# Two-layer transformer trunk: differential attention, latent attention and squared-ReLU MLPs

A Trainium2 kernel in Tile, and a series of changes to it. Each change is traced through the code, then its result is given.

The kernel takes 512 tokens of width 1024 through a differential-attention layer and a latent-attention layer, each followed by a squared-ReLU MLP, and ends with a final norm. Most matmul operands are split into a high and a low `F32R` part, and `mm3` or `mm2` sums most of their products in PSUM banks of the tags `acc`, `s`, `tr` and `o`. Python generators interleave the work: `Filler` issues projection matmuls, `Weave` steps attention tasks tick by tick, and `Later` releases follow-up steps after a given amount of matmul time. Most activations share the `big` slots, weights pass through `raw`, `wh` and `wl`, and constants, the residual `res` and the `key_rests` pairs stay in the `const` pool. The tile framework derives all semaphores from the order in which the code accesses each tile.

## The inputs

The reference program's inputs, by name, type and shape:

~~~text
x: float32 [1, 512, 1024]
attn_norm_g: float32 [2, 1024]
w_qkv_a: float32 [1, 1024, 3072]
lambda_q1: float32 [1, 64]
lambda_k1: float32 [1, 64]
lambda_q2: float32 [1, 64]
lambda_k2: float32 [1, 64]
subln_g: float32 [1, 128]
w_o_a: float32 [1, 1024, 1024]
kv_in_norm_g: float32 [1024]
w_dkv: float32 [1024, 320]
kv_norm_g: float32 [256]
w_ukv: float32 [256, 2048]
w_dq: float32 [1, 1024, 384]
q_norm_g: float32 [1, 384]
w_uq: float32 [1, 384, 1536]
w_o_b: float32 [1, 1024, 1024]
mlp_norm_g: float32 [2, 1024]
w_up: float32 [2, 1024, 4096]
w_down: float32 [2, 4096, 1024]
final_norm_g: float32 [1024]
~~~

## The kernel

This version passes the check below.

~~~python
import math
from contextlib import ExitStack
import numpy as np
import concourse.bass as bass
import concourse.tile as tile
from concourse import mybir
from concourse._compat import with_exitstack
F32 = mybir.dt.float32
F32R = mybir.dt.float32r
AF = mybir.ActivationFunctionType
ALU = mybir.AluOpType
P = 128
T = 512
NT = T // P
D = 1024
KD = D // P
DFF = 4096
NH = 8
HD = 64
EPS = 1e-6
SUBLN_EPS = 1e-5
LAMBDA_INIT = 0.8 - 0.6 * math.exp(-0.3 * 0)
SCALE_A = HD ** -0.5
SCALE_B = (128 + 64) ** -0.5
MASKED = -1e30
KEY_RESTS = 4
G_ATTN_A, G_ATTN_B, G_MLP_A, G_MLP_B, G_KVIN, G_KV, G_Q, G_SUB = 0, 8, 16, 24, 32, 40, 42, 45
G_ROWS = 46
class Engines:
    class Ordered:
        def __init__(self, owner, engine):
            self.owner, self.engine = owner, engine
        def __getattr__(self, name):
            op = getattr(self.engine, name)
            if name == "dma_start" or not self.owner.kept:
                return op
            def call(*args, **kw):
                return self.owner.tc.keep_in_program_order(op(*args, **kw))
            return call
    def __init__(self, tc):
        self.tc, self.kept = tc, False
        self.sync = tc.nc.sync
        self.vector, self.scalar, self.tensor, self.gpsimd = (
            self.Ordered(self, e) for e in (tc.nc.vector, tc.nc.scalar, tc.nc.tensor, tc.nc.gpsimd))
class Weights:
    RAW, DEPTH = 4, 3
    def __init__(self, nc, pool, size):
        self.nc, self.pool, self.size = nc, pool, size
        self.specs, self.raws, self.parts = [], [], []
        self.taken = self.split = 0
        self.eng = nc.vector
    def add(self, name, shape, loads, beside=False, outs=None, eng=None):
        self.specs.append((name, shape, loads, beside, outs, eng or self.eng))
        return len(self.specs) - 1
    def tile(self, dt, name, tag, shape, bufs):
        n = shape[1] * shape[2]
        assert n <= self.size, (name, shape)
        t = self.pool.tile([P, self.size], dt, name=name, tag=tag, bufs=bufs)
        return t[:, :n].rearrange("p (a b) -> p a b", b=shape[2])
    def load(self, upto):
        while len(self.raws) < min(upto, len(self.specs)):
            name, shape, loads, *_ = self.specs[len(self.raws)]
            raw = self.tile(F32, name + "r", "raw", shape, self.RAW)
            for to, src in loads:
                self.nc.sync.dma_start(raw[to], src)
            self.raws.append(raw)
    def prep_h(self, upto):
        while len(self.parts) < min(upto, len(self.specs)):
            n = len(self.parts)
            self.load(n + 1)
            name, shape, _, beside, outs, eng = self.specs[n]
            h = self.tile(F32R, name + "h", "wh", (P, shape[1], shape[2] * (2 if beside else 1)), self.DEPTH)
            l = h if beside else self.tile(F32R, name + "l", "wl", shape, self.DEPTH)
            for d, v in outs or [(lambda t: t[:, :, :shape[2]], lambda t: t)]:
                self.nc.scalar.copy(d(h), v(self.raws[n]))
            self.parts.append((h, l))
    def prep(self, upto):
        self.prep_h(upto)
        while self.split < min(upto, len(self.specs)):
            n = self.split
            name, shape, _, beside, outs, eng = self.specs[n]
            h, l = self.parts[n]
            to = l[:, :, shape[2]:] if beside else l
            for d, v in outs or [(lambda t: t[:, :, :shape[2]], lambda t: t)]:
                eng.tensor_sub(d(to), v(self.raws[n]), d(h).bitcast(F32))
            self.raws[n] = None
            self.split += 1
            self.load(n + 1 + self.RAW)
    def get(self, n):
        assert n == self.taken, (n, self.taken, self.specs[n][0])
        self.taken += 1
        self.prep(n + 1)
        got, self.parts[n] = self.parts[n], None
        return got
    def ahead(self):
        self.prep(self.taken + 1)
class Filler:
    def __init__(self, jobs):
        self.gen = self.chain(jobs)
        self.left = sum(c for c, _ in jobs)
        self.debt = 0.0
    @staticmethod
    def chain(jobs):
        for _, job in jobs:
            yield from job()
    def pull(self, us):
        self.debt += us
        while self.debt > 0:
            c = next(self.gen, None)
            if c is None:
                self.left = self.debt = 0.0
                return
            self.debt -= c
            self.left -= c
    def drain(self):
        self.pull(1e9)
class Later:
    def __init__(self):
        self.now, self.count, self.due = 0.0, 0, []
    def add(self, us, fn):
        self.count += 1
        self.due.append((self.now + us, self.count, fn))
        self.due.sort(key=lambda d: d[:2])
    def spent(self, us):
        self.now += us
        while self.due and self.due[0][0] <= self.now:
            self.due.pop(0)[2]()
    def flush(self):
        while self.due:
            self.due.pop(0)[2]()
class Weave:
    def __init__(self, later):
        self.active, self.later, self.fill = [], later, None
    def tick(self, share, fill):
        n = max(1, len(self.active))
        for t in list(self.active):
            if next(t, StopIteration) is StopIteration:
                self.active.remove(t)
            else:
                fill.pull(share / n)
        if not self.active:
            fill.pull(share)
    def run(self, tasks, per, fill, marks):
        total, n = fill.left, 0
        self.fill = fill
        while n < len(tasks) * per or self.active:
            if n % per == 0 and n < len(tasks) * per:
                self.active.insert(0, tasks[n // per])
            (n0, us0), (n1, us1) = next(((p, q) for p, q in zip(marks, marks[1:]) if n < q[0]), (marks[-1],) * 2)
            target = us1 if n1 == n0 else us0 + (us1 - us0) * (n + 1 - n0) / (n1 - n0)
            self.tick(max(0.0, target - (total - fill.left)), fill)
            n += 1
        fill.drain()
    def need(self, there):
        while not there():
            if self.fill.left > 0:
                self.fill.pull(3 * PASS * 512)
            else:
                self.later.flush()
def side(jobs, task, every):
    fill = Filler(jobs)
    while next(task, StopIteration) is not StopIteration:
        fill.pull(every)
    fill.drain()
ALL = slice(None)
UNIT = 1152
PASS = 0.000422
POOL, DVE = (lambda nc: nc.gpsimd), (lambda nc: nc.vector)
SPACE = 0.5
OUT_US = (2.3, 2.6)
ROPE_US = (7, 9.0)
AT_TABLES = 3.5
AT_B = (6.5, 10.0)
AT_U = (19.0, 22.0)
AT_C = (29.0, 30.5)
ROPE_E = (POOL, POOL)
W_E = POOL
FIRST_E = (DVE, DVE, DVE, POOL, DVE, POOL)
FIRST_BE = (DVE, DVE, DVE, POOL)
LAT_E = (DVE, DVE)
KV_TAGS = ("tr", "s")
V0_TAGS = ("o", "s")
QR_TAG = "tr"
OP_TAGS = ("acc", "s", "acc", "s", "acc")
FIRST_A, FIRST_B = 8.0, 6.0
LAG_A = (2, 1, 2, 2)
LAG_B = (1, 1, 2, 2)
LAG_N = (2, 2, 4, 1)
MARKS_A = ((0, 8.0), (56, 104.0), (76, 128.0))
MARKS_B = ((0, 3.0), (24, 22.5), (36, 36.2), (48, 38.0), (70, 54.0))
ORDER_A = (1, 2, 4, 3, 9, 5, 10, 6, 11, 7)
@with_exitstack
def trunk(ctx: ExitStack, tc: tile.TileContext, io: dict, out: bass.AP):
    nc = Engines(tc)
    PSUM = bass.MemoryType.PSUM
    const = ctx.enter_context(tc.tile_pool(name="const", bufs=1))
    wp = ctx.enter_context(tc.tile_pool(name="wp", bufs=1))
    ap = ctx.enter_context(tc.tile_pool(name="ap", bufs=1))
    ps = ctx.enter_context(tc.tile_pool(name="ps", bufs=1, space=PSUM))
    NBIG = 43
    BANKS = {"acc": 3, "s": 2, "tr": 2, "o": 1}
    def big(name, dt=F32):
        return ap.tile([P, T], dt, name=name, tag="big", bufs=NBIG)
    def small(name, n=8):
        return ap.tile([P, n], F32, name=name, tag="small", bufs=48)
    def bank(name, tag):
        return ps.tile([P, T], F32, name=name, tag=tag, bufs=BANKS[tag])
    def xs_set(name):
        t = [[ap.tile([P, 4, T], F32R, name=f"{name}{n}{m}", tag="xs", bufs=4) for m in "hl"] for n in range(2)]
        return t, [tuple(t[c // 4][m][:, c % 4, :] for m in range(2)) for c in range(KD)]
    W = Weights(nc, wp, UNIT)
    later = Later()
    weave = Weave(later)
    def w_view(w, c0, n, k0, nk):
        return w.rearrange("(k p) m -> p k m", p=P)[:, k0:k0 + nk, c0:c0 + n]
    def w_unit(w, c0, n, k0, nk, name, **kw):
        return W.add(name, (P, nk, n), [((ALL,), w_view(w, c0, n, k0, nk))], **kw)
    def w_units(w, c0, n, name, k0=0, nk=KD, step=4):
        return [(w_unit(w, c0, n, k, min(step, k0 + nk - k), f"{name}_{k}"), k - k0, min(step, k0 + nk - k))
                for k in range(k0, k0 + nk, step)]
    def rsqrt_cols(dst, ms, eps, scale=None):
        n = ms.shape[1]
        e = small("rs_e", n)
        if scale is None:
            nc.vector.tensor_scalar_add(e, ms, eps)
        else:
            nc.vector.tensor_scalar(e, ms, scale, eps, op0=ALU.mult, op1=ALU.add)
        nc.gpsimd.tensor_tensor(dst, e, mhalf.to_broadcast([P, n]), op=ALU.pow)
    def transposes(dst, src_of, n=NT):
        for i in range(n):
            nc.tensor.transpose(dst[:, i * P:(i + 1) * P], src_of(i), ident)
    def row_wide(cols, name):
        wide = big(name + "_w")
        nc.vector.tensor_copy(wide.rearrange("p (i q) -> p i q", q=P),
                              cols.unsqueeze(2).to_broadcast([P, NT, P]))
        return wide
    def row_ps(wide, name):
        dst = bank(name + "_ps", "tr")
        transposes(dst, lambda i: wide[:, i * P:(i + 1) * P])
        return dst
    def split_into(h, l, src, scale=None):
        if scale is None:
            nc.scalar.copy(h, src)
            nc.vector.tensor_sub(l, src, h.bitcast(F32))
        else:
            nc.scalar.activation(h, src, AF.Copy, scale=scale)
            nc.vector.scalar_tensor_tensor(l, src, scale, h.bitcast(F32), op0=ALU.mult, op1=ALU.subtract)
    def split(src, name, scale=None, tiles=None):
        h, l = tiles or (big(name + "h", F32R), big(name + "l", F32R))
        split_into(h, l, src, scale)
        return h, l
    def mm3(dst, a, b, start, stop):
        (ah, al), (bh, bl) = a, b
        nc.tensor.matmul(dst, ah, bh, start=start, stop=False)
        nc.tensor.matmul(dst, ah, bl, start=False, stop=False)
        nc.tensor.matmul(dst, al, bh, start=False, stop=stop)
        us = 3 * PASS * max(256, dst.shape[-1])
        later.spent(us)
        return us
    def sub(pair, *idx):
        return tuple(t[idx] for t in pair)
    def square_sum(src, accum, first, eng=POOL):
        if first:
            nc.scalar.activation(accum, src, AF.Square)
        else:
            sq = big("sq")
            nc.scalar.activation(sq, src, AF.Square)
            eng(nc).tensor_add(accum, accum, sq)
    def col_sums(src, dst, name):
        d = bank(name + "ps", "tr")
        for i in range(NT):
            nc.tensor.matmul(d[:, 2 * i:2 * i + 2], src[:, i * P:(i + 1) * P], ones[:, 0:2].bitcast(F32),
                             start=True, stop=True)
        nc.vector.tensor_copy(dst, d[:, 0:2 * NT:2])
    def project(units, xs, name, done, n_m=2):
        nk = sum(n for _, _, n in units)
        def job():
            dsts = [bank(f"{name}_{m}", "acc") for m in range(n_m)]
            for u, k0, n in units:
                w = W.get(u)
                for m in range(n_m):
                    for k in range(n):
                        yield mm3(dsts[m], sub(w, ALL, k, slice(m * P, (m + 1) * P)), xs[k0 + k],
                                  k0 + k == 0, k0 + k == nk - 1)
                        if m == k == 0:
                            W.ahead()
                    if k0 + n == nk:
                        done(m, dsts[m])
        return nk * n_m * 3 * PASS * T, job
    def values(units, wsel, xs, nk, rcol, got, name, tags=("acc", "acc")):
        def job(ws=None):
            if ws is None:
                ws = [(W.get(u), k0, n) for u, k0, n in units]
            for pr in range(2):
                vh, vl = big(f"{name}vh{pr}", F32R), big(f"{name}vl{pr}", F32R)
                dst = bank(f"{name}vps{pr}", tags[pr])
                for ii in range(2):
                    tok = slice((2 * pr + ii) * P, (2 * pr + ii + 1) * P)
                    for w, k0, n in ws:
                        for k in range(n):
                            yield mm3(dst[:, ii * 256:(ii + 1) * 256], sub(xs[k0 + k], ALL, tok),
                                      wsel(w, k), k0 + k == 0, k0 + k == nk - 1)
                for ii in range(2):
                    def part(ii=ii, dst=dst, vh=vh, vl=vl, pr=pr):
                        cols = slice(ii * 256, (ii + 1) * 256)
                        split_into(vh[:, cols], vl[:, cols], dst[:, cols],
                                   None if rcol is None else rcol[:, 2 * pr + ii:2 * pr + ii + 1])
                    later.add(ii * SPACE, part)
                later.add(SPACE, lambda vh=vh, vl=vl: got.append((vh, vl)))
                W.ahead()
        return nk * NT * 3 * PASS * 256, job
    def v_of(got):
        return lambda hh: lambda j: sub(got[j // 2], ALL, slice((j % 2) * 256 + hh * P, (j % 2) * 256 + (hh + 1) * P))
    def out_proj(w, heads, h0, n, finish, name, tags=("acc",)):
        step = 2
        units = [w_unit(w, m * P, step * P, h0, n, f"{name}w{h0}{m}") for m in range(0, KD, step)]
        def job():
            for at, u in enumerate(units):
                wu = W.get(u)
                for m in range(step):
                    c = step * at + m
                    dst = bank(f"{name}{h0}{c}", tags[c % len(tags)])
                    for k in range(n):
                        yield mm3(dst, sub(wu, ALL, k, slice(m * P, (m + 1) * P)), heads[h0 + k], k == 0, k == n - 1)
                        if m == k == 0:
                            W.ahead()
                    nc.vector.tensor_add(res[:, c, :], dst, res[:, c, :])
                    if finish is not None:
                        finish(c)
        return n * KD * 3 * PASS * T, job
    HALVES = (slice(0, HD), slice(HD, P))
    key_heads, keys_read = [], set()
    key_rests = [[const.tile([P, T], F32R, name=f"krest{n}{c}") for c in range(2)] for n in range(KEY_RESTS)]
    for pair in key_rests:
        for c in range(2):
            nc.gpsimd.memset(pair[c][HALVES[1 - c], :].bitcast(F32), 0.0)
    def stack_q(t, name):
        got = [big(f"{name}s{c}", F32R) for c in range(2)]
        def step(c):
            own, other, s = HALVES[c], HALVES[1 - c], got[c]
            nc.scalar.copy(s[own, :], t[own, :])
            nc.vector.tensor_sub(s[other, :], t[own, :], s[own, :].bitcast(F32))
        return got, [lambda: step(0), lambda: step(1)]
    def stack_k(t, name):
        at, old = len(key_heads), key_heads[-len(key_rests):]
        assert at < len(key_rests) or old[0] in keys_read, "the slot's last keys are still to be read"
        got = [[big(f"{name}d{c}", F32R) for c in range(2)], key_rests[at % len(key_rests)]]
        key_heads.append(int(name[1:]))
        def step(c):
            own, other = HALVES[c], HALVES[1 - c]
            s, rest = got[0][c], got[1][c]
            nc.scalar.copy(s[own, :], t[own, :])
            nc.scalar.copy(s[other, :], t[own, :])
            nc.vector.tensor_sub(rest[own, :], t[own, :], s[own, :].bitcast(F32))
        return got, [lambda: step(0), lambda: step(1)]
    def plain(t, name):
        h, l = big(name + "h", F32R), big(name + "l", F32R)
        return (h, l), [lambda: split_into(h, l, t)]
    def mm2(dst, q, k, rest, tok, n, start):
        nc.tensor.matmul(dst, q[:, tok], k[:, :n], start=start, stop=False)
        nc.tensor.matmul(dst, q[:, tok], rest[:, :n], start=False, stop=True)
        later.spent(2 * PASS * max(256, n))
    def rope(src, tabs, got, name, parts=plain):
        cosr, sinr = tabs
        t, sw = big(name + "t"), big(name + "sw")
        def swap(b):
            o = (b ^ 1) * 32
            nc.scalar.copy(sw[b * 32:(b + 1) * 32, :], src[o:o + 32, :])
        def turn():
            ROPE_E[0](nc).tensor_mul(sw, sw, sinr)
        for b in range(4):
            later.add(b * SPACE, lambda b=b: swap(b))
        later.add(SPACE, lambda: nc.vector.tensor_mul(t, src, cosr))
        later.add(4 * SPACE, turn)
        later.add(ROPE_US[0], lambda: ROPE_E[1](nc).tensor_add(t, t, sw))
        def done():
            pair, steps = parts(t, name)
            for n, step in enumerate(steps + [lambda: got.append(pair)]):
                later.add(min(n, len(steps) - 1) * SPACE, step)
        later.add(ROPE_US[1], done)
    def tables(rb, name):
        cosr, sinr = big(name + "c"), big(name + "s")
        nc.vector.tensor_mul(cosr, cos0, rb)
        nc.vector.tensor_mul(sinr, sin0, rb)
        return cosr, sinr
    def wait(ticks):
        for _ in range(ticks):
            yield
    def softmax_parts(s, i, scale, total, name):
        n = P * (i + 1)
        st = small(name + "st", 1)
        sm = big(name + "sm")
        nc.vector.tensor_tensor_reduce(
            sm[:, :n], s[:, :n], mask[:, T - n:], -scale, 3e38, ALU.add, ALU.min, st)
        nc.scalar.activation(sm[:, :n], sm[:, :n], AF.Exp, bias=st, scale=-1.0, accum_out=total)
        return sm
    class Head:
        def __init__(self, name, at, quarter, hh):
            self.name, self.at, self.quarter, self.hh = name, at, quarter, hh
            self.o = self.a = None
    def attend(hd, a, i, lag):
        name, gq, ii = hd.name, i // 2, i % 2
        if ii == 0:
            hd.a = [ap.tile([P, 4, 2 * P], F32R, name=f"{name}at{n}{gq}", tag=f"at{n}", bufs=2) for n in "hl"]
        ath, atl = hd.a
        tr = bank(f"{name}tr{i}", "tr")
        transposes(tr, lambda j: a[:, j * P:(j + 1) * P], i + 1)
        cols = (ALL, slice(0, i + 1), slice(ii * P, (ii + 1) * P))
        src = tr[:, :(i + 1) * P].rearrange("p (j q) -> p j q", q=P)
        nc.scalar.copy(ath[cols], src)
        nc.vector.tensor_sub(atl[cols], src, ath[cols].bitcast(F32))
        if ii == 0:
            return
        yield from wait(lag)
        if gq == 0:
            hd.o = bank(name + "o", "o")
        weave.need(lambda: len(hd.quarter.v) == 2)
        vs = hd.quarter.vs(hd.hh)
        for j in range(i + 1):
            lo = P if j == i else 0
            mm3(hd.o[:, gq * 2 * P + lo:(gq + 1) * 2 * P], vs(j), (ath[:, j, lo:], atl[:, j, lo:]), j == 0, j == i)
    def task_a(hd, i, heads):
        name, n, tok = hd.name, P * (i + 1), slice(i * P, (i + 1) * P)
        qt = hd.quarter
        weave.need(lambda: len(qt.qs) > hd.hh and len(qt.ks) > hd.hh)
        q, k = qt.qs[hd.hh], qt.ks[hd.hh]
        if i == 0:
            hd.z = small(name + "z", 4)
        z0, z1 = hd.z[:, i:i + 1], small(name + "z1", 1)
        got = []
        for c in range(2):
            s = bank(f"{name}s{i}{c}", "s")
            mm2(s[:, :n], q[c], k[0][c], k[1][c], tok, n, True)
            got.append(softmax_parts(s, i, SCALE_A, (z0, z1)[c], f"{name}{i}{c}"))
        if i == NT - 1:
            keys_read.add(hd.at)
        yield from wait(LAG_A[1])
        p0, p1 = got
        f = small(name + "f", 1)
        nc.vector.reciprocal(f, z1)
        nc.vector.tensor_scalar(f, f, z0, nlam, op0=ALU.mult, op1=ALU.mult)
        nc.vector.scalar_tensor_tensor(p0[:, :n], p1[:, :n], f, p0[:, :n], op0=ALU.mult, op1=ALU.add)
        yield from wait(LAG_A[2])
        yield from attend(hd, p0, i, LAG_A[3])
        if i < NT - 1:
            return
        yield from wait(LAG_N[0])
        osb = big(name + "osb")
        nc.scalar.copy(osb, hd.o)
        yield from wait(LAG_N[1])
        otok = bank(name + "otok", "tr")
        transposes(otok, lambda j: osb[:, j * P:(j + 1) * P])
        ss, r = small(name + "ss", 4), small(name + "r", 4)
        junk = big(name + "junk")
        for j in range(NT):
            cols = slice(j * P, (j + 1) * P)
            nc.scalar.activation(junk[:, cols], otok[:, cols], AF.Square, accum_out=ss[:, j:j + 1])
        e = small(name + "e", 4)
        nc.vector.scalar_tensor_tensor(e, hd.z, SUBLN_EPS, hd.z, op0=ALU.mult, op1=ALU.mult)
        nc.vector.scalar_tensor_tensor(e, ss, 1.0 / P, e, op0=ALU.mult, op1=ALU.add)
        nc.gpsimd.tensor_tensor(r, e, mhalf.to_broadcast([P, 4]), op=ALU.pow)
        yield from wait(LAG_N[2])
        wide = row_wide(r, name + "rb")
        yield from wait(LAG_N[3])
        rbo = row_ps(wide, name + "rb")
        nc.vector.scalar_tensor_tensor(osb, osb, gsub, rbo, op0=ALU.mult, op1=ALU.mult)
        heads[hd.at] = split(osb, name + "on")
    def task_b(hd, i, heads):
        name, n, tok = hd.name, P * (i + 1), slice(i * P, (i + 1) * P)
        qt = hd.quarter
        weave.need(lambda: len(qt.qs) > hd.hh and len(qt.ks) > hd.hh and qt.qr and krs)
        s = bank(f"{name}s{i}", "s")
        mm3(s[:, :n], sub(qt.qs[hd.hh], ALL, tok), sub(qt.ks[hd.hh], ALL, slice(0, n)), True, False)
        mm2(s[:, :n], qt.qr[0][hd.hh], *krs[0], tok, n, False)
        tot, rcp = small(name + "tot", 1), small(name + "rc", 1)
        p = softmax_parts(s, i, SCALE_B, tot, f"{name}{i}")
        yield from wait(LAG_B[1])
        nc.vector.reciprocal(rcp, tot)
        nc.vector.tensor_scalar_mul(p[:, :n], p[:, :n], rcp)
        yield from wait(LAG_B[2])
        yield from attend(hd, p, i, LAG_B[3])
        if i == NT - 1:
            yield from wait(LAG_N[0])
            heads[hd.at] = split(hd.o, name + "on")
    w_qkv = io["w_qkv_a"].rearrange("o d m -> (o d) m")
    w_oa = io["w_o_a"].rearrange("o d m -> (o d) m")
    w_dkv, w_ukv = io["w_dkv"], io["w_ukv"]
    w_dq = io["w_dq"].rearrange("o d m -> (o d) m")
    w_uq = io["w_uq"].rearrange("o d m -> (o d) m")
    w_ob = io["w_o_b"].rearrange("o d m -> (o d) m")
    class Quarter:
        def __init__(self):
            self.qs, self.ks, self.v = [], [], []
            self.vs = v_of(self.v)
            self.qr = []
    xs_a, xs_m0, xs_q, xs_kv, xs_m1 = [], [], [], [], []
    rt, heads_a, heads_b = [], [None] * NH, [None] * NH
    r0 = small("r0", 4)
    def v_job(qt):
        return values(w_units(w_qkv, 2 * D + 256 * qt, 256, f"wv{qt}"), lambda w, k: sub(w, ALL, k),
                      xs_a, KD, r0, quarters_a[qt].v, f"va{qt}")
    def qk_jobs(h):
        q = quarters_a[h // 2]
        return [project(w_units(w_qkv, at + P * h, P, f"w{nm}{h}", step=KD), xs_a, f"{nm}{h}",
                        lambda m, dst, nm=nm, got=got, parts=parts: rope(dst, rt, got, f"{nm}{h}", parts), n_m=1)
                for at, nm, got, parts in ((0, "q", q.qs, stack_q), (D, "k", q.ks, stack_k))]
    def split_for(xm, gi, ssq):
        def finish(c):
            split_into(*xm[c], res[:, c, :], g(gi + c))
            square_sum(res[:, c, :], ssq[0], c == 0)
        return finish
    ssq_m0, ssq_b, ssq_m1 = [], [], []
    W.eng = W_E(nc)
    quarters_a = [Quarter() for _ in range(4)]
    first_a = [v_job(0)]
    first_a += qk_jobs(0)
    fill_a = []
    for n in ORDER_A:
        fill_a += qk_jobs(n) if n < NH else [v_job(n - NH)]
    for u, e in enumerate(FIRST_E):
        W.specs[u] = W.specs[u][:-1] + (e(nc),)
    fill_a.append(out_proj(w_oa, heads_a, 0, 4, None, "oa"))
    W.eng = nc.vector
    last_a = [out_proj(w_oa, heads_a, 4, 4, split_for(xs_m0, G_MLP_A, ssq_m0), "oa", OP_TAGS)]
    r2b = []
    def hidden(w_up, xs, half, hid, name):
        def done(m, dst):
            a = big(name + "a")
            nc.scalar.activation(a, dst, AF.Relu)
            nc.vector.tensor_mul(a, dst, a)
            hid.append(split(a, name + "h", tiles=key_rests[len(hid)] if len(hid) < len(key_rests) else None))
        return [project(w_units(w_up, half * 2048 + mp * 256, 256, f"{name}u{half}{mp}"), xs, f"{name}u{half}{mp}", done)
                for mp in range(8)]
    def down_features(w_dn, hid, half, finish, name):
        def done(mp, m, dst):
            c = 2 * mp + m
            t = big(name + "t")
            nc.vector.tensor_mul(t, dst, r2b[0])
            (nc.gpsimd if half == 0 else nc.vector).tensor_add(res[:, c, :], res[:, c, :], t)
            if finish is not None:
                finish(c)
        return [project(w_units(w_dn, mp * 256, 256, f"{name}d{half}{mp}", k0=16 * half, nk=16), hid, f"{name}d{half}{mp}",
                        lambda m, dst, mp=mp: done(mp, m, dst)) for mp in range(4)]
    def finish_b(c):
        split_into(*xs_q[c], res[:, c, :], g(G_ATTN_B + c))
        xs_kv.append(split(res[:, c, :], f"xkv{c}", g(G_KVIN + c)))
        square_sum(res[:, c, :], ssq_b[0], c == 0)
    hid0 = [[], []]
    up0, down0 = [None, None], [None, None]
    for half in range(2):
        up0[half] = hidden(io["w_up"][0], xs_m0, half, hid0[half], "m0")
        down0[half] = down_features(io["w_down"][0], hid0[half], half, finish_b if half else None, "m0")
    us, cs, raw_u, raw_c = [], [], [], []
    spare_pairs = list(key_rests)
    ssq_u, ssq_c = [], []
    krs, tkq = [], {}
    def raw_latent(to, gains, ssq):
        def done(m, dst):
            t = big(f"lat{gains}{m}")
            nc.scalar.activation(t, dst, AF.Copy, scale=g(gains + m))
            to.append(t)
            square_sum(dst, ssq[0], m == 0, LAT_E[1])
        return done
    dq = project(w_units(w_dq, 0, 384, "wdq", step=3), xs_q, "dq", raw_latent(raw_u, G_Q, ssq_u), n_m=3)
    dkv = project(w_units(w_dkv, 0, 256, "wdkv"), xs_kv, "dkv", raw_latent(raw_c, G_KV, ssq_c))
    kr_u = w_unit(w_dkv, 256, HD, 0, KD, "wkr", beside=True)
    def kr_done(dst):
        lo, kr = big("krlo"), big("kr")
        nc.scalar.copy(lo[0:HD, :], dst[HD:P, :])
        nc.vector.tensor_add(kr[0:HD, :], dst[0:HD, :], lo[0:HD, :])
        nc.scalar.copy(kr[HD:P, :], kr[0:HD, :])
        rope(kr, tkq["k"], krs, "kr")
    def kr_job():
        w, _ = W.get(kr_u)
        dst = bank("kr_ps", "acc")
        for k in range(KD):
            xh, xl = xs_kv[k]
            if k:
                nc.tensor.matmul(dst[0:HD, :], w[:, k, 0:HD], xl, start=False, stop=False)
            nc.tensor.matmul(dst, w[:, k, :], xh, start=k == 0, stop=k == KD - 1)
            if k == 0:
                nc.tensor.matmul(dst[0:HD, :], w[:, k, 0:HD], xl, start=False, stop=False)
            later.spent(2 * PASS * T)
            yield 2 * PASS * T
            if k == 0:
                W.ahead()
        kr_done(dst)
    krj = (2 * KD * PASS * T, kr_job)
    def kvq_jobs(qt):
        q = Quarter()
        def pairs(w, k, at):
            return sub(w, ALL, k, slice(at, at + P))
        def heads_mul(kind, units, sel, xin, nk, got, nm):
            def job():
                w = W.get(units)
                for hh in range(2):
                    dst = bank(f"{nm}{qt}{hh}", KV_TAGS[hh % len(KV_TAGS)] if qt == 0 else "acc")
                    for k in range(nk):
                        yield mm3(dst, pairs(w, k, sel(hh)), xin[k], k == 0, k == nk - 1)
                    if hh == 0:
                        W.ahead()
                    got.append(split(dst, f"{nm}{qt}{hh}"))
                if kind == "q":
                    dst = bank(f"qr{qt}", QR_TAG if qt == 0 else "acc")
                    for k in range(nk):
                        yield mm3(dst, pairs(w, k, 2 * P), xin[k], k == 0, k == nk - 1)
                    rope(dst, (cos0, sin0), q.qr, f"qr{qt}", stack_q)
                else:
                    w4 = tuple(t.rearrange("p k (h m) -> p k h m", h=2) for t in w)
                    _, v = values(None, lambda w, k: sub(w, ALL, k, ALL, slice(P, 2 * P)), xin, nk, None, q.v, f"vb{qt}", V0_TAGS if qt == 0 else ("acc", "acc"))
                    yield from v([(w4, 0, nk)])
            return (2 * nk + (nk if kind == "q" else nk * 2)) * 3 * PASS * T, job
        outs = [
            (lambda t: t[:, :, 0:2 * P].rearrange("p k (h m) -> p k h m", h=2),
             lambda t: t.rearrange("p k (h m) -> p k h m", h=2)[:, :, :, 0:P]),
            (lambda t: t[:, :, 2 * P:3 * P].rearrange("p k (h m) -> p k h m", h=2),
             lambda t: t.rearrange("p k (h m) -> p k h m", h=2)[:, :, :, P:P + HD]),
        ]
        uq = w_unit(w_uq, 384 * qt, 384, 0, 3, f"wuq{qt}", outs=outs)
        ukv = w_unit(w_ukv, 512 * qt, 512, 0, 2, f"wukv{qt}")
        return q, [heads_mul("q", uq, lambda hh: hh * P, us, 3, q.qs, "qn"),
                   heads_mul("kv", ukv, lambda hh: hh * 2 * P, cs, 2, q.ks, "kn")]
    W.eng = W_E(nc)
    quarters_b, fill_b = [], []
    n_first_b = len(W.specs)
    q, first_b = kvq_jobs(0)
    quarters_b.append(q)
    for qt in range(3):
        q, js = kvq_jobs(qt + 1)
        quarters_b.append(q)
        fill_b += js
    for u, e in enumerate(FIRST_BE):
        W.specs[n_first_b + u] = W.specs[n_first_b + u][:-1] + (e(nc),)
    fill_b.append(out_proj(w_ob, heads_b, 0, 4, None, "ob"))
    W.eng = nc.vector
    last_b = [out_proj(w_ob, heads_b, 4, 4, split_for(xs_m1, G_MLP_B, ssq_m1), "ob", OP_TAGS)]
    hid1 = [[], []]
    r2c = small("r2c", 4)
    rtok = []
    fss = const.tile([P, NT, 2], F32, name="fss")
    fr = const.tile([P, NT], F32, name="fr")
    out_d = out.rearrange("o (i p) d -> (o i) p d", p=P)
    def down_tokens(w_dn, hid, half, fc, last):
        units = [(w_unit(w_dn, fc * T, T, 16 * half + k, 2, f"m1d{half}{fc}_{k}"), k) for k in range(0, 16, 2)]
        tags = ("s", "s", "tr", "tr") if (half + fc) % 2 else ("acc", "acc", "acc", "o")
        late = 2 if last else 0
        def job():
            dsts = [bank(f"m1d{half}{fc}{i}", t) for i, t in enumerate(tags)]
            def mul(i, w, k):
                for kk in range(2):
                    yield mm3(dsts[i], sub(hid[k + kk], ALL, slice(i * P, (i + 1) * P)), sub(w, ALL, kk),
                              k + kk == 0, k + kk == 15)
            for u, k in units[:8 - late]:
                w = W.get(u)
                for i in range(NT):
                    yield from mul(i, w, k)
                    if i == 1:
                        W.ahead()
                    if k == 14:
                        token_done(i, dsts[i], half, fc)
            ws = [(W.get(u), k) for u, k in units[8 - late:]]
            for i in range(NT if late else 0):
                for w, k in ws:
                    yield from mul(i, w, k)
                token_done(i, dsts[i], half, fc)
        return 16 * NT * 3 * PASS * T, job
    def token_done(i, dst, half, fc):
        t = rtok[i][fc]
        nc.vector.scalar_tensor_tensor(t, dst, r2c[:, i:i + 1], t, op0=ALU.mult, op1=ALU.add)
        if half == 0:
            return
        junk = big("fjunk")
        nc.scalar.activation(junk, t, AF.Square, accum_out=fss[:, i, fc:fc + 1])
        if fc == 0:
            nc.gpsimd.tensor_mul(t, t, gfin[0][:, :T])
            nc.vector.tensor_scalar(fss[:, i, 0:1], fss[:, i, 0:1], 1.0 / D, EPS, op0=ALU.mult, op1=ALU.add)
            return
        e, f = small("fe", 1), fr[:, i:i + 1]
        nc.vector.tensor_scalar(e, fss[:, i, 1:2], 1.0 / D, fss[:, i, 0:1], op0=ALU.mult, op1=ALU.add)
        nc.gpsimd.tensor_tensor(f, e, mhalf, op=ALU.pow)
        def out_first():
            o0 = rtok[i][0]
            nc.scalar.activation(o0, o0, AF.Copy, scale=f)
            nc.scalar.dma_start(out_d[i][:, :T], o0)
        def out_second():
            nc.vector.scalar_tensor_tensor(t, t, f, gfin[0][:, T:], op0=ALU.mult, op1=ALU.mult)
            nc.sync.dma_start(out_d[i][:, T:], t)
        later.add(OUT_US[0], out_first)
        later.add(OUT_US[1], out_second)
    up1, down1 = [None, None], [None, None]
    for half in range(2):
        up1[half] = hidden(io["w_up"][1], xs_m1, half, hid1[half], "m1")
        down1[half] = [down_tokens(io["w_down"][1], hid1[half], half, fc, half == 1 and fc == 1) for fc in range(2)]
    x_d = io["x"].rearrange("o (i p) d -> (o i) p d", p=P)
    xt = [[big(f"xt{i}{n}") for n in range(2)] for i in range(NT)]
    def load_x(i, eng):
        for n in range(2):
            eng.dma_start(xt[i][n], x_d[i][:, n * T:(n + 1) * T])
    ident = const.tile([P, P], F32, name="ident")
    gcol = const.tile([P, G_ROWS], F32, name="gcol")
    cos0 = const.tile([P, T], F32, name="cos0")
    sin0 = const.tile([P, T], F32, name="sin0")
    mask = const.tile([P, T], F32, name="mask")
    lam4 = const.tile([P, 4, HD], F32, name="lam4")
    gfin = []
    def gain_rows(to, *names):
        at = 0
        for name, n in names:
            src = io[name]
            if len(src.shape) == 2:
                src = src.rearrange("l d -> (l d)")
            nc.sync.dma_start(to[at:at + n, :], src.rearrange("(r p) -> r p", p=P))
            at += n
    def gain_cols(rows, n, at):
        gps = bank(f"gps{at}", "o")
        nc.tensor.transpose(gps[:, :n], rows, ident[:n, :n])
        nc.scalar.copy(gcol[:, at:at + n], gps[:, :n])
    def g(i):
        return gcol[:, i:i + 1]
    grow_attn = const.tile([16, P], F32, name="grow_attn")
    grow_rest = const.tile([G_ROWS - 16, P], F32, name="grow_rest")
    nc.scalar.dma_start(ident, io["c_ident"])
    gain_rows(grow_attn, ("attn_norm_g", 16))
    load_x(0, nc.sync)
    W.load(1)
    load_x(1, nc.sync)
    W.load(2)
    for i in range(2, NT):
        load_x(i, nc.sync)
    W.load(4)
    gain_rows(grow_rest, ("mlp_norm_g", 16), ("kv_in_norm_g", 8), ("kv_norm_g", 2), ("q_norm_g", 3), ("subln_g", 1))
    nc.sync.dma_start(cos0, io["c_cos"])
    nc.sync.dma_start(sin0, io["c_sin"])
    nc.sync.dma_start(mask, io["c_mask"])
    for n, name in enumerate(("lambda_q1", "lambda_k1", "lambda_q2", "lambda_k2")):
        nc.sync.dma_start(lam4[:, n, :], io[name].broadcast_to([P, HD]))
    mhalf = const.tile([P, 1], F32, name="mhalf")
    nc.kept = True
    nc.vector.memset(mhalf, -0.5)
    ones = const.tile([P, P], F32R, name="ones")
    nc.vector.memset(ones.bitcast(F32), 1.0)
    lexp = const.tile([P, 2], F32, name="lexp")
    nc.scalar.activation(lexp[:, 0:1], mhalf, AF.Exp)
    gain_cols(grow_attn, 16, G_ATTN_A)
    res = const.tile([P, KD, T], F32, name="res")
    xa, pairs_a = xs_set("xa")
    xs_a += pairs_a
    ss0 = small("ss0", 8)
    def turn_x(i):
        tok = slice(i * P, (i + 1) * P)
        trs = [bank(f"xT{i}{n}", "s" if i % 2 else "tr") for n in range(2)]
        for n in range(2):
            transposes(trs[n], lambda c: xt[i][n][:, c * P:(c + 1) * P])
        yield
        tr4 = [t.rearrange("p (c q) -> p c q", q=P) for t in trs]
        x4 = [big(f"x32{i}{n}").rearrange("p (c q) -> p c q", q=P) for n in range(2)]
        for n in range(2):
            gains = gcol[:, G_ATTN_A + 4 * n:G_ATTN_A + 4 * n + 4]
            nc.vector.tensor_mul(x4[n], tr4[n], gains.unsqueeze(2).to_broadcast([P, 4, P]))
        if i == 0:
            W.prep_h(1)
        else:
            nc.vector.tensor_copy(res[:, 0:4, tok], tr4[0])
        for n in range(2):
            nc.scalar.copy(xa[n][0][:, :, tok], x4[n])
        if i == 0:
            W.prep(1)
        for n, eng in enumerate((nc.gpsimd, nc.vector) if i == 0 else (nc.vector, nc.gpsimd)):
            h, l = xa[n]
            eng.tensor_sub(l[:, :, tok], x4[n], h[:, :, tok].bitcast(F32))
        if i == 0:
            nc.vector.tensor_copy(res[:, 0:4, tok], tr4[0])
            W.prep(2)
        nc.scalar.copy(res[:, 4:8, tok], tr4[1])
        yield
    def sum_x(i):
        junk = big(f"junk{i}")
        for n in range(2):
            nc.scalar.activation(junk, xt[i][n], AF.Square, accum_out=ss0[:, 2 * i + n:2 * i + n + 1])
        if i % 2:
            ms = small("ms0", 2)
            nc.vector.tensor_add(ms, ss0[:, 2 * i - 2:2 * i + 2:2], ss0[:, 2 * i - 1:2 * i + 2:2])
            rsqrt_cols(r0[:, i - 1:i + 1], ms, EPS, 1.0 / D)
    fill = Filler(first_a)
    v_tile = first_a[0][0] / NT
    turns = [turn_x(i) for i in range(NT)]
    for i in (0, 0, 1, 1):
        next(turns[i])
    fill.pull(0.5 * v_tile)
    next(turns[2])
    fill.pull(0.5 * v_tile)
    next(turns[3])
    next(turns[2])
    next(turns[3])
    W.prep(3)
    sum_x(0)
    sum_x(1)
    fill.pull(v_tile)
    sum_x(2)
    sum_x(3)
    fill.pull(v_tile)
    gain_cols(grow_rest, G_ROWS - 16, 16)
    wide = row_wide(r0, "rb0")
    lprod = const.tile([P, 2, HD], F32, name="lprod")
    lsum = const.tile([P, 2], F32, name="lsum")
    nc.vector.tensor_mul(lprod, lam4[:, 0::2, :], lam4[:, 1::2, :])
    nc.vector.reduce_sum(lsum, lprod, axis=mybir.AxisListType.X)
    nc.scalar.activation(lexp, lsum, AF.Exp)
    nlam = const.tile([P, 1], F32, name="nlam")
    nc.vector.tensor_sub(nlam, lexp[:, 1:2], lexp[:, 0:1])
    nc.vector.tensor_scalar_add(nlam, nlam, -LAMBDA_INIT)
    gsub = const.tile([P, 1], F32, name="gsub")
    nc.vector.tensor_scalar_mul(gsub, g(G_SUB), 1.0 - LAMBDA_INIT)
    fill.pull(v_tile)
    nc.kept = False
    fill.pull(AT_TABLES)
    rt += tables(row_ps(wide, "rb0"), "ta")
    fill.drain()
    tasks = [task_a(hd, i, heads_a) for hd in (Head(f"a{h}", h, quarters_a[h // 2], h % 2) for h in range(NH))
             for i in range(NT)]
    fill = Filler(fill_a)
    fill.pull(FIRST_A)
    weave.run(tasks, LAG_A[0], fill, MARKS_A)
    _, pairs_m = xs_set("xm")
    xs_m0 += pairs_m
    ssq_m0.append(big("ssq_m0"))
    Filler(last_a).drain()
    def mlp_scale(ssq, r2, name):
        ssc, r = small(name + "ssc", 4), small(name + "r", 4)
        col_sums(ssq, ssc, name + "cs")
        rsqrt_cols(r, ssc, EPS, 1.0 / D)
        nc.vector.tensor_mul(r2, r, r)
        yield
    def scale0():
        yield
        pair = split(ssq_m0[0], "m0cs")
        yield
        sums = bank("m0sums", "tr")
        for n, part in enumerate(pair):
            nc.tensor.matmul(sums, ones, part, start=n == 0, stop=n == 1)
        t = big("m0r2b")
        nc.vector.tensor_scalar(t, sums, 1.0 / D, EPS, op0=ALU.mult, op1=ALU.add)
        nc.vector.reciprocal(t, t)
        r2b.append(t)
    side(up0[0], scale0(), 10.0)
    Filler(down0[0] + up0[1]).drain()
    _, pairs_q = xs_set("xq")
    xs_q += pairs_q
    ssq_b.append(big("ssq_b"))
    Filler(down0[1]).drain()
    rB, r2B = small("rB", 4), small("r2B", 4)
    ssq_u.append(big("ssq_u"))
    ssq_c.append(big("ssq_c"))
    def scale_b():
        s = small("bssc", 4)
        col_sums(ssq_b[0], s, "csb")
        rsqrt_cols(rB, s, EPS, 1.0 / D)
        nc.vector.tensor_mul(r2B, rB, rB)
        w = row_wide(rB, "rbB")
        yield
        tkq["k"] = tables(row_ps(w, "rbB"), "tk")
    def latent(raw, to, ssq, n, name):
        t, r = small(name + "s", 4), small(name + "r", 4)
        col_sums(ssq[0], t, name + "cs")
        nc.vector.tensor_mul(t, t, r2B)
        rsqrt_cols(r, t, EPS, 1.0 / n)
        nc.vector.tensor_mul(r, r, rB)
        w = row_wide(r, name + "rb")
        yield
        row = big(name + "rbs")
        nc.scalar.copy(row, row_ps(w, name + "rb"))
        for m, x in enumerate(raw):
            LAT_E[0](nc).tensor_mul(x, x, row)
            to.append(split(x, f"{name}{m}", tiles=spare_pairs.pop(0) if spare_pairs else None))
    def stages(gen, *at):
        for us in at:
            later.add(us, lambda: next(gen, None))
    stages(scale_b(), *AT_B)
    stages(latent(raw_u, us, ssq_u, 384, "lq"), *AT_U)
    stages(latent(raw_c, cs, ssq_c, 256, "lc"), *AT_C)
    Filler([dq, dkv, krj] + first_b).drain()
    tasks = [task_b(hd, i, heads_b) for hd in (Head(f"b{h}", h, quarters_b[h // 2], h % 2) for h in range(NH))
             for i in range(NT)]
    fill = Filler(fill_b)
    fill.pull(FIRST_B)
    weave.run(tasks, LAG_B[0], fill, MARKS_B)
    _, pairs_m = xs_set("xn")
    xs_m1 += pairs_m
    ssq_m1.append(big("ssq_m1"))
    Filler(last_b).drain()
    def scale1():
        yield
        yield from mlp_scale(ssq_m1[0], r2c, "m1")
        for i in range(NT):
            rtok.append([big(f"rt{i}{n}") for n in range(2)])
            for n in range(2):
                tr = bank(f"rT{i}{n}", "tr")
                transposes(tr, lambda c: res[:, 4 * n + c, i * P:(i + 1) * P])
                nc.scalar.copy(rtok[i][n], tr)
                yield
    side(up1[0], scale1(), 4.0)
    gfin.append(ap.tile([P, D], F32, name="gfin", tag="atl", bufs=2))
    nc.sync.dma_start(gfin[0], io["final_norm_g"].rearrange("(o d) -> o d", o=1).broadcast_to([P, D]))
    Filler(down1[0] + up1[1] + down1[1][:1]).drain()
    nc.kept = True
    Filler(down1[1][1:]).drain()
    later.flush()
_INS = [
    "x", "attn_norm_g", "w_qkv_a", "lambda_q1", "lambda_k1", "lambda_q2", "lambda_k2", "subln_g", "w_o_a",
    "kv_in_norm_g", "w_dkv", "kv_norm_g", "w_ukv", "w_dq", "q_norm_g", "w_uq", "w_o_b",
    "mlp_norm_g", "w_up", "w_down", "final_norm_g",
]
def _constants():
    f = np.float32
    pos = np.arange(T, dtype=f)
    inv = (f(10000.0) ** (-np.arange(0, HD, 2, dtype=f) / f(HD))).astype(f)
    ang = (pos[:, None] * inv[None, :]).astype(f)
    cos, sin = np.cos(ang).astype(f).T, np.sin(ang).astype(f).T
    mask = np.zeros((P, T), f)
    mask[:, T - P:] = np.where(np.arange(P)[None, :] <= np.arange(P)[:, None], f(0), f(MASKED))
    return {
        "c_ident": np.eye(P, dtype=f),
        "c_cos": np.ascontiguousarray(np.concatenate([cos] * 4)),
        "c_sin": np.ascontiguousarray(np.concatenate([-sin, sin] * 2)),
        "c_mask": mask,
    }
def kernel(**inputs):
    import concourse.bacc as bacc
    from concourse.bass_utils import run_bass_kernel_spmd
    nc = bacc.Bacc("TRN2", target_bir_lowering=False, num_devices=1, dynamic_dma_scratch_size=1024)
    arrays, io = {}, {}
    given = {n: np.ascontiguousarray(inputs[n]) for n in _INS}
    given.update(_constants())
    for name, a in given.items():
        arrays[f"in_{name}"] = a
        io[name] = nc.dram_tensor(f"in_{name}", a.shape, mybir.dt.from_np(a.dtype), kind="ExternalInput").ap()
    out = nc.dram_tensor("out", (1, T, D), F32, kind="ExternalOutput").ap()
    with tile.TileContext(nc) as tc:
        trunk(tc, io, out)
    r = run_bass_kernel_spmd(nc, [arrays], core_ids=[0])
    return r.results[0]["out"]
~~~

## The check

Each version is built for the chip and then run in the instruction-level simulator with its race detector on. The run must end, and the outputs must be finite and agree with the reference within bounds. A version can fail by a data race (a PSUM bank conflict among them), a semaphore race, a deadlock, NaN or inf, wrong values, a read of memory that it has not written, or a refusal by the build. The simulator fills memory that was never written with NaN and refuses most reads of bytes that still belong to an earlier tile. Tile gives a tile its slot at its first write; tiles of one tag take their slots in the order in which the code first writes them, while other ready work may be reordered; a deadlock over slots is found when the kernel is built.

## Change 1, to the kernel above

~~~diff
--- before.py
+++ after.py
@@ -197,7 +197,7 @@
     wp = ctx.enter_context(tc.tile_pool(name="wp", bufs=1))
     ap = ctx.enter_context(tc.tile_pool(name="ap", bufs=1))
     ps = ctx.enter_context(tc.tile_pool(name="ps", bufs=1, space=PSUM))
-    NBIG = 43
+    NBIG = 41
     BANKS = {"acc": 3, "s": 2, "tr": 2, "o": 1}
     def big(name, dt=F32):
         return ap.tile([P, T], dt, name=name, tag="big", bufs=NBIG)
@@ -528,7 +528,7 @@
             a = big(name + "a")
             nc.scalar.activation(a, dst, AF.Relu)
             nc.vector.tensor_mul(a, dst, a)
-            hid.append(split(a, name + "h", tiles=key_rests[len(hid)] if len(hid) < len(key_rests) else None))
+            hid.append(split(a, name + "h"))
         return [project(w_units(w_up, half * 2048 + mp * 256, 256, f"{name}u{half}{mp}"), xs, f"{name}u{half}{mp}", done)
                 for mp in range(8)]
     def down_features(w_dn, hid, half, finish, name):
@@ -672,7 +672,7 @@
         junk = big("fjunk")
         nc.scalar.activation(junk, t, AF.Square, accum_out=fss[:, i, fc:fc + 1])
         if fc == 0:
-            nc.gpsimd.tensor_mul(t, t, gfin[0][:, :T])
+            nc.gpsimd.tensor_mul(t, t, gfin[:, :T])
             nc.vector.tensor_scalar(fss[:, i, 0:1], fss[:, i, 0:1], 1.0 / D, EPS, op0=ALU.mult, op1=ALU.add)
             return
         e, f = small("fe", 1), fr[:, i:i + 1]
@@ -683,7 +683,7 @@
             nc.scalar.activation(o0, o0, AF.Copy, scale=f)
             nc.scalar.dma_start(out_d[i][:, :T], o0)
         def out_second():
-            nc.vector.scalar_tensor_tensor(t, t, f, gfin[0][:, T:], op0=ALU.mult, op1=ALU.mult)
+            nc.vector.scalar_tensor_tensor(t, t, f, gfin[:, T:], op0=ALU.mult, op1=ALU.mult)
             nc.sync.dma_start(out_d[i][:, T:], t)
         later.add(OUT_US[0], out_first)
         later.add(OUT_US[1], out_second)
@@ -702,7 +702,7 @@
     sin0 = const.tile([P, T], F32, name="sin0")
     mask = const.tile([P, T], F32, name="mask")
     lam4 = const.tile([P, 4, HD], F32, name="lam4")
-    gfin = []
+    gfin = const.tile([P, D], F32, name="gfin")
     def gain_rows(to, *names):
         at = 0
         for name, n in names:
@@ -892,15 +892,13 @@
         yield
         yield from mlp_scale(ssq_m1[0], r2c, "m1")
         for i in range(NT):
-            rtok.append([big(f"rt{i}{n}") for n in range(2)])
+            rtok.append([t.bitcast(F32) for t in key_rests[i]])
             for n in range(2):
                 tr = bank(f"rT{i}{n}", "tr")
                 transposes(tr, lambda c: res[:, 4 * n + c, i * P:(i + 1) * P])
                 nc.scalar.copy(rtok[i][n], tr)
                 yield
     side(up1[0], scale1(), 4.0)
-    gfin.append(ap.tile([P, D], F32, name="gfin", tag="atl", bufs=2))
-    nc.sync.dma_start(gfin[0], io["final_norm_g"].rearrange("(o d) -> o d", o=1).broadcast_to([P, D]))
     Filler(down1[0] + up1[1] + down1[1][:1]).drain()
     nc.kept = True
     Filler(down1[1][1:]).drain()
~~~

The change lowers NBIG to 41, gives the hidden pairs big tiles, places rtok in key_rests, makes gfin a const tile, and removes gfin's late allocation with the dma_start beside it. Two things are to be checked: whether gfin holds final_norm_g before token_done reads it, and whether 41 big slots suffice for every tile alive at once through the second MLP.

`gfin` becomes `const.tile([P, D], F32, name="gfin")`, and the diff deletes the `dma_start` that filled it. `token_done` still reads `gfin[:, :T]` and `gfin[:, T:]`, so these reads have no write before them. That is a second fault; `token_done` lies downstream of the first MLP, where scheduling already stops.

`hid0[1]` now holds 16 pairs, 32 `big` tiles, and each `down0[1]` job reads them all. `m0r2b` and `ssq_b` make 34. `finish_b` adds two tiles per `c`, kept for `dkv`: 40 after `c` = 2. `xkv3h` is the 41st, and `xkv3l` waits.

Tiles of one tag are first written in code order, so `t` for `c` = 4 queues behind `xkv3l`. Its `tensor_mul` would empty `m0d12_0`. The three `acc` banks hold `m0d12_0`, `m0d12_1` and `m0d13_0`, so `m0d13_1` gets none. Its matmuls must still read all 32 hidden tiles, so no hidden slot returns to `xkv3l`. The circle is closed: a deadlock.

Verdict: it deadlocks.

Result: the version deadlocked.

~~~text
DeadlockException: Deadlock detected!
Tile xkv3l_5079 (needed by I-5081, InstTensorScalarPtr from kernel.py::247) is waiting for a slot of tag 'big' of pool 'ap' (bufs=41); all of that tag's slots are held by m0hh_4235, m0hh_4254, m0hh_4311, m0hh_4330, m0hh_4387, m0hh_4406, m0hh_4463, m0hh_4482, m0hh_4539, m0hh_4558, m0hh_4615, m0hh_4634, m0hh_4691, m0hh_4710, m0hh_4767, m0hh_4786, m0hl_4236, m0hl_4255, m0hl_4312, m0hl_4331, m0hl_4388, m0hl_4407, m0hl_4464, m0hl_4483, m0hl_4540, m0hl_4559, m0hl_4616, m0hl_4635, m0hl_4692, m0hl_4711, m0hl_4768, m0hl_4787, m0r2b_3201, ssq_b_4794, xkv0h_4910, xkv0l_4911, xkv1h_4932, xkv1l_4933, xkv2h [cut]
[cut]
~~~

## Change 2, to the kernel above

~~~diff
--- before.py
+++ after.py
@@ -215,8 +215,10 @@
         return w.rearrange("(k p) m -> p k m", p=P)[:, k0:k0 + nk, c0:c0 + n]
     def w_unit(w, c0, n, k0, nk, name, **kw):
         return W.add(name, (P, nk, n), [((ALL,), w_view(w, c0, n, k0, nk))], **kw)
-    def w_units(w, c0, n, name, k0=0, nk=KD, step=4):
-        return [(w_unit(w, c0, n, k, min(step, k0 + nk - k), f"{name}_{k}"), k - k0, min(step, k0 + nk - k))
+    turned = [(lambda t: t.rearrange("p k (m j z) -> p (k m) j z", z=2, j=HD // 2),
+               lambda t: t.rearrange("p k (m z j) -> p (k m) j z", z=2, j=HD // 2))]
+    def w_units(w, c0, n, name, k0=0, nk=KD, step=4, **kw):
+        return [(w_unit(w, c0, n, k, min(step, k0 + nk - k), f"{name}_{k}", **kw), k - k0, min(step, k0 + nk - k))
                 for k in range(k0, k0 + nk, step)]
     def rsqrt_cols(dst, ms, eps, scale=None):
         n = ms.shape[1]
@@ -229,14 +231,9 @@
     def transposes(dst, src_of, n=NT):
         for i in range(n):
             nc.tensor.transpose(dst[:, i * P:(i + 1) * P], src_of(i), ident)
-    def row_wide(cols, name):
-        wide = big(name + "_w")
-        nc.vector.tensor_copy(wide.rearrange("p (i q) -> p i q", q=P),
-                              cols.unsqueeze(2).to_broadcast([P, NT, P]))
-        return wide
-    def row_ps(wide, name):
+    def row_ps(cols, name):
         dst = bank(name + "_ps", "tr")
-        transposes(dst, lambda i: wide[:, i * P:(i + 1) * P])
+        transposes(dst, lambda i: cols[:, i:i + 1].to_broadcast([P, P]))
         return dst
     def split_into(h, l, src, scale=None):
         if scale is None:
@@ -363,15 +360,11 @@
     def rope(src, tabs, got, name, parts=plain):
         cosr, sinr = tabs
         t, sw = big(name + "t"), big(name + "sw")
-        def swap(b):
-            o = (b ^ 1) * 32
-            nc.scalar.copy(sw[b * 32:(b + 1) * 32, :], src[o:o + 32, :])
         def turn():
             ROPE_E[0](nc).tensor_mul(sw, sw, sinr)
-        for b in range(4):
-            later.add(b * SPACE, lambda b=b: swap(b))
+        later.add(0, lambda: nc.vector.stream_shuffle(sw, src, [r ^ 1 for r in range(32)]))
         later.add(SPACE, lambda: nc.vector.tensor_mul(t, src, cosr))
-        later.add(4 * SPACE, turn)
+        later.add(2 * SPACE, turn)
         later.add(ROPE_US[0], lambda: ROPE_E[1](nc).tensor_add(t, t, sw))
         def done():
             pair, steps = parts(t, name)
@@ -459,10 +452,8 @@
         nc.vector.scalar_tensor_tensor(e, hd.z, SUBLN_EPS, hd.z, op0=ALU.mult, op1=ALU.mult)
         nc.vector.scalar_tensor_tensor(e, ss, 1.0 / P, e, op0=ALU.mult, op1=ALU.add)
         nc.gpsimd.tensor_tensor(r, e, mhalf.to_broadcast([P, 4]), op=ALU.pow)
-        yield from wait(LAG_N[2])
-        wide = row_wide(r, name + "rb")
-        yield from wait(LAG_N[3])
-        rbo = row_ps(wide, name + "rb")
+        yield from wait(LAG_N[2] + LAG_N[3])
+        rbo = row_ps(r, name + "rb")
         nc.vector.scalar_tensor_tensor(osb, osb, gsub, rbo, op0=ALU.mult, op1=ALU.mult)
         heads[hd.at] = split(osb, name + "on")
     def task_b(hd, i, heads):
@@ -613,8 +604,10 @@
         outs = [
             (lambda t: t[:, :, 0:2 * P].rearrange("p k (h m) -> p k h m", h=2),
              lambda t: t.rearrange("p k (h m) -> p k h m", h=2)[:, :, :, 0:P]),
-            (lambda t: t[:, :, 2 * P:3 * P].rearrange("p k (h m) -> p k h m", h=2),
-             lambda t: t.rearrange("p k (h m) -> p k h m", h=2)[:, :, :, P:P + HD]),
+        ] + [
+            (lambda t, h=h: t[:, :, 2 * P + h * HD:2 * P + (h + 1) * HD].rearrange("p k (j z) -> p k j z", z=2),
+             lambda t, h=h: t[:, :, h * (P + HD) + P:(h + 1) * (P + HD)].rearrange("p k (z j) -> p k j z", z=2))
+            for h in range(2)
         ]
         uq = w_unit(w_uq, 384 * qt, 384, 0, 3, f"wuq{qt}", outs=outs)
         ukv = w_unit(w_ukv, 512 * qt, 512, 0, 2, f"wukv{qt}")
@@ -800,7 +793,6 @@
     sum_x(3)
     fill.pull(v_tile)
     gain_cols(grow_rest, G_ROWS - 16, 16)
-    wide = row_wide(r0, "rb0")
     lprod = const.tile([P, 2, HD], F32, name="lprod")
     lsum = const.tile([P, 2], F32, name="lsum")
     nc.vector.tensor_mul(lprod, lam4[:, 0::2, :], lam4[:, 1::2, :])
@@ -814,7 +806,7 @@
     fill.pull(v_tile)
     nc.kept = False
     fill.pull(AT_TABLES)
-    rt += tables(row_ps(wide, "rb0"), "ta")
+    rt += tables(row_ps(r0, "rb0"), "ta")
     fill.drain()
     tasks = [task_a(hd, i, heads_a) for hd in (Head(f"a{h}", h, quarters_a[h // 2], h % 2) for h in range(NH))
              for i in range(NT)]
@@ -856,19 +848,17 @@
         col_sums(ssq_b[0], s, "csb")
         rsqrt_cols(rB, s, EPS, 1.0 / D)
         nc.vector.tensor_mul(r2B, rB, rB)
-        w = row_wide(rB, "rbB")
         yield
-        tkq["k"] = tables(row_ps(w, "rbB"), "tk")
+        tkq["k"] = tables(row_ps(rB, "rbB"), "tk")
     def latent(raw, to, ssq, n, name):
         t, r = small(name + "s", 4), small(name + "r", 4)
         col_sums(ssq[0], t, name + "cs")
         nc.vector.tensor_mul(t, t, r2B)
         rsqrt_cols(r, t, EPS, 1.0 / n)
         nc.vector.tensor_mul(r, r, rB)
-        w = row_wide(r, name + "rb")
         yield
         row = big(name + "rbs")
-        nc.scalar.copy(row, row_ps(w, name + "rb"))
+        nc.scalar.copy(row, row_ps(r, name + "rb"))
         for m, x in enumerate(raw):
             LAT_E[0](nc).tensor_mul(x, x, row)
             to.append(split(x, f"{name}{m}", tiles=spare_pairs.pop(0) if spare_pairs else None))
@@ -920,8 +910,8 @@
     mask[:, T - P:] = np.where(np.arange(P)[None, :] <= np.arange(P)[:, None], f(0), f(MASKED))
     return {
         "c_ident": np.eye(P, dtype=f),
-        "c_cos": np.ascontiguousarray(np.concatenate([cos] * 4)),
-        "c_sin": np.ascontiguousarray(np.concatenate([-sin, sin] * 2)),
+        "c_cos": np.ascontiguousarray(np.tile(np.repeat(cos, 2, axis=0), (2, 1))),
+        "c_sin": np.ascontiguousarray(np.tile(np.stack([-sin, sin], axis=1).reshape(HD, T), (2, 1))),
         "c_mask": mask,
     }
 def kernel(**inputs):
~~~

The change makes rope exchange neighbouring partitions with one stream_shuffle, reorders c_cos, c_sin and weight columns for that, and has row_ps transpose broadcast columns directly instead of a row_wide copy. Two things are to be checked: whether row_ps yields the same rows from a broadcast view, and whether the projection columns behind every rope call follow the pair order of c_cos and c_sin.

`row_ps` now transposes `cols[:, i:i + 1].to_broadcast([P, P])`. Partition p of that view shows `cols[p, i]` in all 128 columns, the same values that block i of `wide` held. After the transpose every partition of `dst` has `cols[p, i]` at column i * 128 + p, so the rows are unchanged.

The list `[r ^ 1 for r in range(32)]` exchanges rows 2j and 2j + 1, and `c_cos` and `c_sin` give both rows angle j. Projected row 2j + z must therefore come from weight column 32z + j. `wuq` does this with its `(j z)` from `(z j)` views. `qk_jobs` calls `w_units(w_qkv, at + P * h, P, f"w{nm}{h}", step=KD)`, and `kr_u` ends in `"wkr", beside=True)`; both leave `outs` as None, so `prep_h` and `prep` keep the columns in their stored order.

In layer A, row 1 is dimension 1, whose partner is row 33, yet it is turned against row 0 by angle 0. In layer B, row 1 of `qr` is dimension 32 while row 1 of `kr` is dimension 1. Both layers form wrong scores, so the output values are wrong.

Verdict: it gives wrong values.

Result: the version gave wrong values.

~~~text
output 0 (1, 512, 1024): relative error 1.129e+00 (under 2e-2 is asked for); farthest at (0, 215, 930): 7.724213600158691 for -7.696760654449463
~~~

## Change 3, to the kernel above

~~~diff
--- before.py
+++ after.py
@@ -23,7 +23,7 @@
 SCALE_A = HD ** -0.5
 SCALE_B = (128 + 64) ** -0.5
 MASKED = -1e30
-KEY_RESTS = 4
+KEY_RESTS = 3
 G_ATTN_A, G_ATTN_B, G_MLP_A, G_MLP_B, G_KVIN, G_KV, G_Q, G_SUB = 0, 8, 16, 24, 32, 40, 42, 45
 G_ROWS = 46
 class Engines:
@@ -245,8 +245,8 @@
         else:
             nc.scalar.activation(h, src, AF.Copy, scale=scale)
             nc.vector.scalar_tensor_tensor(l, src, scale, h.bitcast(F32), op0=ALU.mult, op1=ALU.subtract)
-    def split(src, name, scale=None, tiles=None):
-        h, l = tiles or (big(name + "h", F32R), big(name + "l", F32R))
+    def split(src, name, scale=None):
+        h, l = big(name + "h", F32R), big(name + "l", F32R)
         split_into(h, l, src, scale)
         return h, l
     def mm3(dst, a, b, start, stop):
@@ -329,7 +329,7 @@
                         finish(c)
         return n * KD * 3 * PASS * T, job
     HALVES = (slice(0, HD), slice(HD, P))
-    key_heads, keys_read = [], set()
+    key_heads = [0]
     key_rests = [[const.tile([P, T], F32R, name=f"krest{n}{c}") for c in range(2)] for n in range(KEY_RESTS)]
     for pair in key_rests:
         for c in range(2):
@@ -342,10 +342,8 @@
             nc.vector.tensor_sub(s[other, :], t[own, :], s[own, :].bitcast(F32))
         return got, [lambda: step(0), lambda: step(1)]
     def stack_k(t, name):
-        at, old = len(key_heads), key_heads[-len(key_rests):]
-        assert at < len(key_rests) or old[0] in keys_read, "the slot's last keys are still to be read"
-        got = [[big(f"{name}d{c}", F32R) for c in range(2)], key_rests[at % len(key_rests)]]
-        key_heads.append(int(name[1:]))
+        got = [[big(f"{name}d{c}", F32R) for c in range(2)], key_rests[key_heads[0] % len(key_rests)]]
+        key_heads[0] += 1
         def step(c):
             own, other = HALVES[c], HALVES[1 - c]
             s, rest = got[0][c], got[1][c]
@@ -432,8 +430,6 @@
             s = bank(f"{name}s{i}{c}", "s")
             mm2(s[:, :n], q[c], k[0][c], k[1][c], tok, n, True)
             got.append(softmax_parts(s, i, SCALE_A, (z0, z1)[c], f"{name}{i}{c}"))
-        if i == NT - 1:
-            keys_read.add(hd.at)
         yield from wait(LAG_A[1])
         p0, p1 = got
         f = small(name + "f", 1)
@@ -528,7 +524,7 @@
             a = big(name + "a")
             nc.scalar.activation(a, dst, AF.Relu)
             nc.vector.tensor_mul(a, dst, a)
-            hid.append(split(a, name + "h", tiles=key_rests[len(hid)] if len(hid) < len(key_rests) else None))
+            hid.append(split(a, name + "h"))
         return [project(w_units(w_up, half * 2048 + mp * 256, 256, f"{name}u{half}{mp}"), xs, f"{name}u{half}{mp}", done)
                 for mp in range(8)]
     def down_features(w_dn, hid, half, finish, name):
@@ -551,7 +547,6 @@
         up0[half] = hidden(io["w_up"][0], xs_m0, half, hid0[half], "m0")
         down0[half] = down_features(io["w_down"][0], hid0[half], half, finish_b if half else None, "m0")
     us, cs, raw_u, raw_c = [], [], [], []
-    spare_pairs = list(key_rests)
     ssq_u, ssq_c = [], []
     krs, tkq = [], {}
     def raw_latent(to, gains, ssq):
@@ -672,7 +667,7 @@
         junk = big("fjunk")
         nc.scalar.activation(junk, t, AF.Square, accum_out=fss[:, i, fc:fc + 1])
         if fc == 0:
-            nc.gpsimd.tensor_mul(t, t, gfin[0][:, :T])
+            nc.gpsimd.tensor_mul(t, t, gfin[:, :T])
             nc.vector.tensor_scalar(fss[:, i, 0:1], fss[:, i, 0:1], 1.0 / D, EPS, op0=ALU.mult, op1=ALU.add)
             return
         e, f = small("fe", 1), fr[:, i:i + 1]
@@ -683,7 +678,7 @@
             nc.scalar.activation(o0, o0, AF.Copy, scale=f)
             nc.scalar.dma_start(out_d[i][:, :T], o0)
         def out_second():
-            nc.vector.scalar_tensor_tensor(t, t, f, gfin[0][:, T:], op0=ALU.mult, op1=ALU.mult)
+            nc.vector.scalar_tensor_tensor(t, t, f, gfin[:, T:], op0=ALU.mult, op1=ALU.mult)
             nc.sync.dma_start(out_d[i][:, T:], t)
         later.add(OUT_US[0], out_first)
         later.add(OUT_US[1], out_second)
@@ -702,7 +697,7 @@
     sin0 = const.tile([P, T], F32, name="sin0")
     mask = const.tile([P, T], F32, name="mask")
     lam4 = const.tile([P, 4, HD], F32, name="lam4")
-    gfin = []
+    gfin = const.tile([P, D], F32, name="gfin")
     def gain_rows(to, *names):
         at = 0
         for name, n in names:
@@ -734,6 +729,7 @@
     nc.sync.dma_start(mask, io["c_mask"])
     for n, name in enumerate(("lambda_q1", "lambda_k1", "lambda_q2", "lambda_k2")):
         nc.sync.dma_start(lam4[:, n, :], io[name].broadcast_to([P, HD]))
+    nc.sync.dma_start(gfin, io["final_norm_g"].rearrange("(o d) -> o d", o=1).broadcast_to([P, D]))
     mhalf = const.tile([P, 1], F32, name="mhalf")
     nc.kept = True
     nc.vector.memset(mhalf, -0.5)
@@ -871,7 +867,7 @@
         nc.scalar.copy(row, row_ps(w, name + "rb"))
         for m, x in enumerate(raw):
             LAT_E[0](nc).tensor_mul(x, x, row)
-            to.append(split(x, f"{name}{m}", tiles=spare_pairs.pop(0) if spare_pairs else None))
+            to.append(split(x, f"{name}{m}"))
     def stages(gen, *at):
         for us in at:
             later.add(us, lambda: next(gen, None))
@@ -899,8 +895,6 @@
                 nc.scalar.copy(rtok[i][n], tr)
                 yield
     side(up1[0], scale1(), 4.0)
-    gfin.append(ap.tile([P, D], F32, name="gfin", tag="atl", bufs=2))
-    nc.sync.dma_start(gfin[0], io["final_norm_g"].rearrange("(o d) -> o d", o=1).broadcast_to([P, D]))
     Filler(down1[0] + up1[1] + down1[1][:1]).drain()
     nc.kept = True
     Filler(down1[1][1:]).drain()
~~~

The change lowers KEY_RESTS to 3, drops the keys_read assertion, has split always take big tiles, and makes gfin a const tile loaded with the other constants at the start. Two things are to be checked: whether stack_k refills a key_rests pair only after the last mm2 of its earlier head, and whether 43 big slots hold the hidden pairs and rtok together without a deadlock.

Head h issues its last `mm2` at the start of tick 8h + 6, since tasks start every 2 ticks. Keys are stacked as 0, 1, 2, 4, 3, 5, 6, 7, so heads 4, 3, 5, 6, 7 refill the pairs of 0, 1, 2, 4, 3. Their projections end after 31.1, 41.5, 62.2, 83.0 and 103.7 us of fill. Before ticks 6, 14, 22, 38 and 30 at most 27.4, 41.1, 54.8, 82.2 and 68.5 us are drawn, and `ROPE_US[1]` adds 9.0 us. Every refill is traced after the reads, and the tracked dependency keeps it there.

In the second MLP `hid1` holds 32 `big` tiles and `rtok` eight, leaving three for `a` or `fjunk`; `down1[0]` takes no `big` tile, so it can finish and free 32.

In the first MLP, 32 hidden tiles, `m0r2b`, `ssq_b` and eight `xkv` tiles make 42 after `c` = 3. The 43rd slot serves `sq`, then `t` for `c` = 4, which empties `m0d12_0`. `m0d13_1` gets that bank, its matmuls finish, and 32 slots return for the remaining `xkv` tiles.

In layer B, `us`, `cs` and `krs` hold 12 `big` tiles and quarters 0 and 1 hold 14 each; with the `sm` tiles of ticks 0 to 2 that is 43, and head 0's last reads at tick 3 free five before that tick's own `sm` is written. In `const`, `gfin` adds 4 KiB and the dropped `key_rests` pair returns 4 KiB.

Verdict: it passes the check.

Result: the version passed the check.
